# A change to a kernel

A Trainium2 kernel in Tile. Each change is traced through the code before it is run; then its result is given, and at the end why.

## The inputs

From the reference program:

~~~python
D_MODEL = 1024
BATCH = 1
SEQ = 256
DEPTH = 2
HEAD_DIM = 64
N_HEADS_A = 4
N_HEADS_B = 4
N_HEADS_C = 4
N_HEADS_D = 4
N_KV_D = 2
DIFF_DIM = HEAD_DIM // 2
IDX_HEADS = 8
IDX_DIM = 64
TOPK_MAX = 256
WINDOW = 128
BLOCK = 128
D_FF = 4 * D_MODEL
D_PLE = 256
ROPE_THETA = 10000.0
EPS = 1e-6
NEG_INF = -1e30
MIX_WIDTH = (N_HEADS_A + N_HEADS_B + N_HEADS_C + N_HEADS_D) * HEAD_DIM
SPLIT_WIDTHS = (
    N_HEADS_A * HEAD_DIM, N_HEADS_A * HEAD_DIM, N_HEADS_A * HEAD_DIM,
    IDX_HEADS * IDX_DIM, IDX_DIM, IDX_HEADS,
    N_HEADS_B * HEAD_DIM, N_HEADS_B * HEAD_DIM, N_HEADS_B * HEAD_DIM,
    N_HEADS_B,
    N_HEADS_C * HEAD_DIM, N_HEADS_C * HEAD_DIM, N_HEADS_C * HEAD_DIM,
    N_HEADS_D * HEAD_DIM, N_KV_D * HEAD_DIM, N_KV_D * HEAD_DIM,
)
D_IN = sum(SPLIT_WIDTHS)
ATTN_GROUPS = ((128, 1), (512, 4), (2048, 16))
N_GROUPS = len(ATTN_GROUPS)
HEADS_PER_GROUP = 6
N_ATTN_HEADS = N_GROUPS * HEADS_PER_GROUP
ATTN_WIDTH = N_ATTN_HEADS * HEAD_DIM
def setup_inputs(seed=0):
    out = dict(first_inputs(seed))
    for name, value in second_inputs(seed + 1).items():
        if name != "x":
            out[name + "_2"] = value
    return out
def setup_inputs(seed=0):
    import zlib
    import numpy as np
    out = dict(_drawn_inputs(seed))
    spreads = {}
    factors = {'lambda_q2': 5.467,
     'diff_subln': 2.851,
     'norm_pre_mlp': 2.765,
     'norm_post_mlp': 2.983,
     'rel_bias_2': 8.0,
     'b_in_2': 8.0,
     'sinks': 4.735}
    for name, (base, spread) in spreads.items():
        noise = np.random.default_rng([zlib.crc32(name.encode()), seed]).standard_normal(out[name].shape)
        drawn = base * np.exp(spread * noise) if base else spread * noise
        out[name] = __import__('jax').numpy.asarray(drawn.astype(out[name].dtype))
    for name, factor in factors.items():
        out[name] = (out[name] * factor).astype(out[name].dtype)
    return out
~~~

## The kernel

This version passes the check below. Parts that the changes do not touch are left out, as marked.

~~~python
import math
from contextlib import ExitStack, nullcontext
import numpy as np
import concourse.bass as bass
import concourse.tile as tile
from concourse import mybir
from concourse._compat import with_exitstack
F32 = mybir.dt.float32
F32R = mybir.dt.float32r
I32 = mybir.dt.int32
AF = mybir.ActivationFunctionType
ALU = mybir.AluOpType
AX = mybir.AxisListType
P = 128
D = 1024
S = 256
DEPTH = 2
NT = S // P
KT = D // P
# ... lines 20 to 27 left out
TWO_PI = 2.0 * math.pi
# ... lines 29 to 34 left out
GN_EPS = 1e-5
# ... lines 36 to 47 left out
    half = 128
    inv = (10000.0 ** (-np.arange(half, dtype=np.float64) / half)).astype(f)
    ang = (np.arange(S, dtype=f)[None, :] * inv[:, None]).astype(f).astype(np.float64)
# ... lines 51 to 54 left out
    dec = np.where(n >= m, np.exp(lg[None, :, None] * np.maximum(n - m, 0)), 0.0) / 16.0
# ... lines 56 to 68 left out
class Weights:
    def __init__(self, tc, ctx, raw_bufs, part_bufs):
        self.nc = tc.nc
# ... lines 72 to 80 stand in the diff
        parts = []
        for k0 in range(0, nk, per):
            kn = min(per, nk - k0)
            raw = self.raw.tile([P, 1024], F32, name="wraw", tag="wraw")
            nc.sync.dma_start(raw[:, :kn * nc_].rearrange("p (k c) -> p k c", k=kn),
                              w[(kt0 + k0) * P:(kt0 + k0 + kn) * P, c0:c0 + nc_].rearrange("(k p) c -> p k c", p=P))
            hi = self.hi.tile([P, 1024], F32R, name="whi", tag="whi")
# ... lines 88 to 100 stand in the diff
            hi, lo = parts[j]
            return hi[:, r * nc_:(r + 1) * nc_], lo[:, r * nc_:(r + 1) * nc_]
        return get
    def rows(self, w, k0, nk):
        gets = [self.load(w, k, min(2, k0 + nk - k), 0, 1024) for k in range(k0, k0 + nk, 2)]
        return lambda kt: gets[(kt - k0) // 2](kt)
    def cols(self, w, c0, n, nk=KT):
        per = min(nk, 2048 // n)
        gets = [self.load(w, k0, min(per, nk - k0), c0, n) for k0 in range(0, nk, per)]
        return lambda kt: gets[kt // per](kt)
class Net:
    def __init__(self, ctx, tc, a, out):
        self.tc, self.nc, self.a, self.out, self.ctx = tc, tc.nc, a, out, ctx
        pool = lambda name, bufs, **k: ctx.enter_context(tc.tile_pool(name=name, bufs=bufs, **k))
        self.acc = pool("acc", 4, space=bass.MemoryType.PSUM)
        self.at = pool("at", 4, space=bass.MemoryType.PSUM)
        self.keep = pool("keep", 1)
        self.rows = pool("rows", 2)
        self.small = pool("small", 3)
        self.w = Weights(tc, ctx, 4, 6)
# ... lines 121 to 127 stand in the diff
        self.band = {}
        for rows in (64, 32):
            m = self.band[rows] = self.keep.tile([P, P // rows], F32, name=f"band{rows}")
# ... lines 131 to 133 left out
        self.X = [self.keep.tile([P, D], F32, name=f"x{t}") for t in range(NT)]
    def push(self, gen):
        self.side.append(gen)
    def tick(self, n=1, active=2):
        for _ in range(n):
            for gen in self.side[:active]:
                if next(gen, self) is self:
                    self.side.remove(gen)
    def pin(self, ins):
        self.tc.keep_in_program_order(ins)
    def behind(self, first, *then):
        for ins in then:
            if ins.ins.engine == first.ins.engine:
                self.tc.add_manual_dep(ins.ins, first.ins.name, mybir.DependencyInfo(
                    mybir.DependencyClass.NoSync, mybir.DependencyReason.DATA), reason="behind")
# ... lines 149 to 152 left out
    def order(self, ins, first):
        if self.strict and first:
            self.pin(ins)
    def flush(self):
        while self.late:
            self.late.pop(0)()
    def until(self, *gens):
        while any(g in self.side for g in gens):
            self.tick()
    def drain(self):
        while self.side:
# ... lines 164 to 173 stand in the diff
        self.pin(self.nc.gpsimd.dma_start(t, ap.partition_broadcast(P)))
        return t
    def rsqrt(self, v, scale, eps):
# ... lines 177 to 179 left out
        nc.vector.tensor_scalar(y, v, scale, eps, op0=ALU.mult, op1=ALU.add)
        nc.gpsimd.tensor_tensor(y, y, self.mhalf[:, :n], op=ALU.pow)
        return y
    def split(self, src, hi, lo):
# ... lines 184 to 201 stand in the diff
    @staticmethod
    def terms(kts, first):
        kts, n = list(kts), 2 if first else 0
        return [(kt, 0, w) for kt in kts[:n] for w in (0, 1)] + [(kt, 1, 0) for kt in kts[:n]] + \
            [(kt, *m) for kt in kts[n:] for m in ((0, 0), (1, 0), (0, 1))]
    def mm_tok(self, ps, parts, t, kts, get, start=True, stop=True, kbase=0):
        nc = self.nc
        sl = slice(t * P, (t + 1) * P)
        terms = self.terms(kts, start)
        for n, (kt, x, w) in enumerate(terms):
            self.order(nc.tensor.matmul(ps, self.part(parts, kt)[x][:, sl], get(kt + kbase)[w], start=start and n == 0,
                                        stop=stop and n == len(terms) - 1), n == 0)
            if n % 12 == 11 or n == len(terms) - 1:
                self.tick()
    def mm_pair(self, pss, parts, t, kts, get, start=True, stop=True, kbase=0, apart=0):
        nc = self.nc
        sl = slice(t * P, (t + 1) * P)
        kts = list(kts)
        n0 = len(kts) - apart
# ... lines 221 to 223 left out
        for n, (kt, x, w, js) in enumerate(steps):
# ... lines 225 to 231 left out
    def mm_rows(self, pss, parts, get, nk=KT, start=True, first=None, left=3):
# ... lines 233 to 242 left out
    def mm_dim(self, ps, parts, kts, get, c, start=True, stop=True, kbase=0, **kw):
        nc = self.nc
        for n, kt in enumerate(kts):
            xh, xl = self.part(parts, kt)
            wh, wl = get(kt + kbase)
            wh, wl = wh[:, c:c + P], wl[:, c:c + P]
            first, last = start and n == 0, stop and n == len(kts) - 1
            self.order(nc.tensor.matmul(ps, wh, xh, start=first, stop=False, **kw), n == 0)
# ... lines 251 to 256 stand in the diff
            scr = self.wk.tile([P, 512], F32, name="sq", tag="w2")
            ins = self.nc.scalar.activation(scr[:, :s.shape[-1]], s, AF.Square, accum_out=ss[:, j:j + 1])
            if pin:
                self.pin(ins)
        return ss
# ... lines 262 to 266 left out
        ps = self.bank()
# ... lines 268 to 271 left out
    def tr_alone(self, dsts, src, nb, rows=64):
        ps = self.bank()
# ... lines 274 to 278 left out
    def soft(self, t, qs, ks, add, scale, nh, sm, nm, sink=None):
        nc = self.nc
        nk = (t + 1) * P
# ... lines 282 to 304 left out
    def pv(self, t, pr, v, nh, done):
# ... lines 306 to 311 left out
            pt = self.wk.tile([P, 4, P], F32, name="pt", tag="pt")
# ... lines 313 to 317 left out
            for kb in range(t + 1):
                nc.tensor.matmul(po[:, h * 64:(h + 1) * 64], pts[kb][:, h, :], v(kb, h), start=kb == 0, stop=kb == t)
# ... lines 320 to 344 stand in the diff
        for d, o in ((64, 0), (32, 32)):
            h = d // 2
            cs = self.const.tile([P, NT, d], F32, name=f"cs{d}")
            sn = self.const.tile([P, NT, d], F32, name=f"sn{d}")
# ... lines 349 to 355 left out
        lq = self.lq
# ... lines 357 to 375 left out
        cs, sn = self.csr[d][t], self.snr[d][t]
# ... lines 377 to 381 left out
        nc.vector.tensor_tensor(u3, p3, bc(cs), op=ALU.mult)
# ... lines 383 to 387 left out
        rs = self.small.tile([P, 4], F32, name="rsum", tag="rsum")
# ... lines 389 to 391 left out
    def attend(self, t, qT, kT, v, vhead, add, dst, sink=None):
        sm = self.small.tile([P, 4], F32, name="sm", tag="sm")
        nm = self.small.tile([P, 4], F32, name="nm", tag="nm")
        pr = self.soft(t, lambda h: qT[t][:, h % 2, h // 2, :], lambda h: kT[:, h // 2, :(t + 1) * P], add, 0.125, 4,
                       sm, nm, sink)
        yield
        yield from self.pv(t, pr, lambda kb, h: v[kb][:, vhead(h) * 64:vhead(h) * 64 + 64], 4,
                           lambda po: self.finish(po, sm, dst))
    def index(self, t, iqT, ikT, iw, out):
        nc, wk = self.nc, self.wk
        nk = (t + 1) * P
# ... lines 403 to 428 left out
    def chain(self, *gens):
        for g in gens:
            yield from g
    def differ(self, i, t, qT, kT, v, mix):
        nc, wk = self.nc, self.wk
        nk = (t + 1) * P
# ... lines 435 to 440 left out
            nm = self.small.tile([P, 4], F32, name="nm", tag="nm")
# ... lines 442 to 453 left out
        def norm(po):
            o = wk.tile([P, 4, 64], F32, name="oc", tag="sc")
            sq = wk.tile([P, 4, 64], F32, name="ocs", tag="sc")
            p4 = po.rearrange("p (h e) -> p h e", h=4)
            nc.scalar.activation(o, p4, AF.Copy)
            nc.scalar.activation(sq, p4, AF.Square)
            v4 = self.small.tile([P, 4], F32, name="v4", tag="v4")
            nc.vector.tensor_reduce(v4, sq, axis=AX.X, op=ALU.add)
            r4 = self.rsqrt(v4, 1.0 / 64, EPS)
            nc.vector.tensor_tensor(o, o, r4[:, :, None].to_broadcast([P, 4, 64]), op=ALU.mult)
            nc.vector.tensor_tensor(mix[:, 512:768].rearrange("p (h e) -> p h e", h=4), o,
                                    self.subln[:, i, None, :].to_broadcast([P, 4, 64]), op=ALU.mult)
        yield from self.pv(t, df, lambda kb, h: v[kb][:, h * 64:h * 64 + 64], 4, norm)
    def layer1(self, i, xT):
        nc, a, wk, X = self.nc, self.a, self.wk, self.X
        w_in = a["w_in"][i]
        rstd = [None] * NT
        self.csr, self.snr = {64: [], 32: []}, {64: [], 32: []}
        def scale(t):
            rstd[t] = self.rsqrt(self.total(self.ssq[t]), 1.0 / D, EPS)
            for d in (64, 32):
                for src, dst in ((self.cs, self.csr), (self.sn, self.snr)):
                    m = wk.tile([P, d], F32, name=f"cr{d}", tag=f"cr{d}")
# ... lines 477 to 495 stand in the diff
            nc.scalar.activation(o, ps, AF.Copy, scale=rstd[t])
            return o
        def roped(tag, pss, n, d):
            res = []
            for t in range(NT):
                o = wk.tile([P, 512 if n == 512 else 256], F32, name=tag, tag=tag)[:, :n]
                self.rope(o, pss[t], d, t)
                res.append(o)
            return res
        def q_alone(q, rows=64):
# ... lines 506 to 508 left out
        def qT_kT(q, k):
            kT = wk.tile([P, 2, S], F32, name="kT", tag="kT")
            qT = []
            for t in range(NT):
                if q:
                    qT += q_alone(q[t])
                self.tr_heads(kT, k[t], t, 2)
# ... lines 516 to 527 stand in the diff
        for t in range(NT):
            ik2 = wk.tile([P, 2, 64], F32, name="ik2", tag="rq")
            nc.vector.tensor_copy(ik2, ik[t][:, None, :].to_broadcast([P, 2, 64]))
# ... lines 531 to 535 left out
        sel = [None] * NT
        for t in range(NT):
            self.push(self.index(t, iqT, ikT, iw[t], sel))
# ... lines 539 to 556 stand in the diff
            z = self.small.tile([P, 4], F32, name="bz", tag="bz")
# ... lines 558 to 567 left out
        ps = proj(1608, 512)
# ... lines 569 to 571 left out
        def att_b():
# ... lines 573 to 578 left out
            dec = [wk.tile([P, 4, (t + 1) * P], F32, name="dec", tag=f"df{t}") for t in range(NT)]
# ... lines 580 to 593 left out
            yield
            for t in range(NT):
# ... lines 596 to 606 stand in the diff
        _, kTc = qT_kT(None, ck)
        gen_c = [self.differ(i, t, lambda t: q_alone(cq[t], 32), kTc, vc, mix[t]) for t in range(NT)]
        for gen in gen_c:
            self.push(gen)
        ps = proj(2892, 512)
# ... lines 612 to 620 left out
        get = self.w.rows(a["w_out"][i], 0, KT)
        pss = [[self.bank(self.acc) for _ in range(2)] for _ in range(NT)]
# ... lines 623 to 629 left out
        for gen in gen_d:
# ... lines 631 to 637 stand in the diff
        self.until(gen_c[0], gen_d[0])
        self.transpose_in(mix[0][:, 512:], mT, 0, 4, 4)
        self.mm_pair(pss[0], mT, 0, range(4, 6), get, start=False, stop=False)
        self.mm_pair(pss[1], mT, 1, range(2), get, stop=False)
        self.mm_pair(pss[0], mT, 0, range(6, 8), get, start=False, apart=2)
# ... lines 643 to 649 stand in the diff
        def norm(t):
            ss = self.square_sum(pss[t])
            u = wk.tile([P, D], F32, name="u", tag="w4")
            for j in range(2):
                sl = slice(j * 512, (j + 1) * 512)
                nc.vector.tensor_tensor(u[:, sl], pss[t][j], gboth[:, sl], op=ALU.mult)
            r = self.rsqrt(self.total(ss), 1.0 / D, EPS)
            for j in range(2):
# ... lines 658 to 671 stand in the diff
        self.mm_pair(pss[1], mT, 1, range(4, 6), get, start=False, stop=False)
        norm(0)
# ... lines 674 to 680 stand in the diff
            self.w.pinned = True
            first.append(self.w.load(a["w_mlp_up"][i], 0, 4, 512, 512))
            self.w.pinned = False
        def up(f):
# ... lines 685 to 690 left out
            if f == 0:
                ps = [self.bank() for _ in range(NT)]
                def relu2(t):
                    r = wk.tile([P, 512], F32, name="rlu", tag="w2")
                    nc.scalar.activation(r, ps[t], AF.Relu)
                    self.pin(nc.vector.tensor_tensor(r, ps[t], r, op=ALU.mult))
                    self.transpose_in(r, rT, t, 4)
                for t in range(NT):
# ... lines 699 to 716 stand in the diff
        self.pin(nc.gpsimd.dma_start(pin, a["p"][i, 0].rearrange("(t p) d -> p t d", p=P)))
# ... lines 718 to 736 left out
        get = self.w.rows(a["w_mlp_down"][i], 4 * NG - 8, 8)
        xT = self.new_parts(KT)
# ... lines 739 to 757 left out
        self.strict = False
# ... lines 759 to 767 left out
        get = self.w.rows(a["w_ple_gate"][i], 0, KT)
# ... lines 769 to 772 left out
        pss = [[self.bank(self.acc) for _ in range(2)] for _ in range(NT)]
# ... lines 774 to 780 left out
        self.ssq = [None] * NT
# ... lines 782 to 795 left out
        self.mm_rows(pss, xT, get, first=lambda: gated(0), left=2)
        self.late.append(lambda: gated(1))
# ... lines 798 to 837 stand in the diff
                 df0=1, df1=1)
        with self.tc.tile_pool(name="const1", bufs=1) as self.const, Tags(self.tc, "wk1", b) as self.wk:
            xT = self.begin()
            for i in range(depth):
                xT = self.layer1(i, xT)
# ... lines 843 to 850 left out
        tiles = [self.wk.tile([32, 2, 384], F32, name="bk", tag="w4") for _ in range(3)]
# ... lines 852 to 870 left out
        for j, ps in enumerate(halves):
# ... lines 872 to 886 left out
        nk = (t + 1) * P
# ... lines 888 to 894 left out
        nc, wk = self.nc, self.wk
        lse = self.small.tile([P, 3, 6], F32, name="lse", tag="lse")
        nc.scalar.activation(lse, sm, AF.Ln)
        nc.vector.tensor_tensor(lse, lse, nm, op=ALU.subtract)
# ... lines 899 to 916 left out
    def layer2(self, l, xT):
        nc, a, wk, X = self.nc, self.a, self.wk, self.X
        w_in, b_in = a["w_in_2"][l], a["b_in_2"][l]
        QA, KA, VA, QR, KR, VR, GR, GA, GB = 0, 1152, 2304, 3456, 4480, 5504, 7552, 9600, 10624
        NB = 11648 // P
        btmp = wk.tile([NB, P], F32, name="btmp", tag="sc")
        nc.gpsimd.dma_start(btmp[:, :P], b_in.rearrange("(c p) -> c p", p=P))
        ps = self.bank()
        nc.tensor.transpose(ps[:, :NB], btmp, self.ident[:NB, :NB])
        bT = wk.tile([P, NB], F32, name="bT", tag="bT")
        nc.vector.tensor_copy(bT, ps[:, :NB])
        bias = lambda c: bT[:, c // P:c // P + 1]
# ... lines 929 to 943 stand in the diff
        nms = [self.small.tile([P, 3, 6], F32, name="nms", tag="nms") for _ in range(NT)]
        for g in range(N_GROUPS):
            br = wk.tile([P, 512], F32, name="bva", tag="bv")[:, :384]
            nc.gpsimd.dma_start(br, b_in[VA + 384 * g:VA + 384 * (g + 1)].partition_broadcast(P))
            tab = wk.tile([P, 6, S], F32, name="tab", tag="tab")
# ... lines 949 to 959 left out
                o = wk.tile([P, 512], F32, name="va", tag="v")[:, :384]
# ... lines 961 to 963 left out
            kT = wk.tile([P, 3, S], F32, name="kaT", tag="kaT")
# ... lines 965 to 967 left out
                og[g][t] = wk.tile([P, 6, 64], F32, name="og", tag="og")
# ... lines 969 to 974 left out
        cs, sn = self.retcs[:, 0, :], self.retcs[:, 1, :]
        def ret_qk(h):
            r = R[h]
            r["dec"] = wk.tile([P, S], F32, name="dec", tag="dec")
            nc.gpsimd.dma_start(r["dec"], a["decay"][:, h, :])
            r["bv"] = wk.tile([P, 512], F32, name="bvr", tag="bv")
# ... lines 981 to 997 stand in the diff
        def ret_v(h):
# ... lines 999 to 1005 left out
                nc.vector.tensor_tensor(o, ps, r["bv"], op=ALU.add)
# ... lines 1007 to 1018 left out
                        s = wk.tile([P, S], F32, name="sc", tag="sc")
                        nc.vector.tensor_tensor(s[:, :n], ps[:, :n], r["dec"][:, :n], op=ALU.mult)
# ... lines 1021 to 1030 left out
                        nc.tensor.matmul(ps, r["sc"][kb][x][:, (t - kb) * P:(t - kb + 1) * P], r["v"][kb][w],
                                         start=kb == x == w == 0, stop=kb == t and w == 1)
# ... lines 1033 to 1039 left out
                y = wk.tile([P, 512], F32, name="yr", tag="yr")
                nc.scalar.activation(y, ps, AF.Identity, scale=rs, bias=nb)
                r["y"].append(y)
        def ret_gate(h):
            r = R[h]
# ... lines 1045 to 1057 stand in the diff
                    nc.tensor.transpose(ps[:, j * P:(j + 1) * P], r["y"][t][:, j * P:(j + 1) * P], self.ident)
                z = wk.tile([P, 4, P], F32, name="yz", tag="pt")
# ... lines 1060 to 1081 left out
        mT = self.new_parts(KT)
        wap = a["w_attn_proj_2"][l]
        for c2 in range(4):
# ... lines 1085 to 1103 stand in the diff
            nc.vector.tensor_tensor(flat(1), rp[c2], flat(1), op=ALU.mult)
            nc.vector.tensor_tensor(flat(0), flat(0), flat(1), op=ALU.add)
            self.split(s[:, 0], hi[:, k0:k0 + 2, :], lo[:, k0:k0 + 2, :])
        g1, b1 = self.row(a["ln1_g_2"][l]), self.row(a["ln1_b_2"][l])
        get = self.w.rows(a["w_out_2"][l], 0, KT)
        pss = [[self.bank(self.acc) for _ in range(2)] for _ in range(NT)]
        hT = self.new_parts(KT)
# ... lines 1111 to 1115 left out
        self.mm_rows(pss, mT, get, first=lambda: ln1(0))
        self.late.append(lambda: ln1(1))
        starts = list(range(0, D_FF_2, 512))
        def ff(f0):
# ... lines 1120 to 1128 stand in the diff
                for t, j, k0, k1 in ((0, 0, 0, 8), (0, 1, 0, 4), (1, 0, 0, 8), (0, 1, 4, 8), (1, 1, 0, 8)):
                    self.mm_tok(pss[t][j], hT, t, range(k0, k1), gets[j], k0 == 0, k1 == 8)
# ... lines 1131 to 1133 left out
                    s = wk.tile([P, 512], F32, name="fs", tag="yr")
# ... lines 1135 to 1137 left out
                silu(0)
                self.late.append(lambda: silu(1))
# ... lines 1140 to 1154 stand in the diff
        accs = [[self.bank(self.acc) for _ in range(2)] for _ in range(NT)]
        g2, b2 = self.row(a["ln2_g_2"][l]), self.row(a["ln2_b_2"][l])
# ... lines 1157 to 1164 left out
        k0 = starts[-2] // P
        nk = D_FF_2 // P - k0
        get = self.w.rows(wd, k0, nk)
# ... lines 1168 to 1176 left out
        def ln2(t):
            with self.after(self.z):
                self.z.append(self.layer_norm(t, accs[t], g2, b2, lambda j: after(t, j)))
        self.mm_rows(accs, prev + cur, lambda kt: get(k0 + kt), nk, start=False, first=lambda: ln2(0))
# ... lines 1181 to 1187 stand in the diff
            self.qaT = self.wk.tile([P, 6, S], F32, name="qaT", tag="qaT")
            self.nc.gpsimd.memset(self.qaT, 0.0)
            for l in range(depth):
                xT = self.layer2(l, xT)
            self.flush()
    def run(self, d1=DEPTH, d2=DEPTH):
        with self.tc.tile_pool(name="parts", bufs=5) as self.parts, \
# ... lines 1195 to 1205 left out
    def tile(self, shape, dtype, name, tag):
        return self.pool.tile(shape, dtype, name=name, tag=tag, bufs=self.bufs[tag])
# ... lines 1208 to 1238 left out
~~~

## The check

Each version is built for the chip and then run in the instruction-level simulator with its race detector on. The run must end, and the outputs must be finite and agree with the reference within bounds. A version can fail by a data race, a semaphore race, a deadlock, NaN or inf, wrong values, a read of memory that it has not written, or a refusal by the build. The simulator fills memory that was never written with NaN and refuses most reads of bytes that still belong to an earlier tile. Tile gives a tile its slot at its first write; tiles of one tag take their slots in the order in which the code first writes them, while other ready work may be reordered; a deadlock over slots is found when the kernel is built.

## Change 1, to the kernel above

~~~diff
--- before.py
+++ after.py
@@ -72,9 +72,7 @@
         self.raw = ctx.enter_context(tc.tile_pool(name="wraw", bufs=raw_bufs))
         self.hi = ctx.enter_context(tc.tile_pool(name="whi", bufs=part_bufs))
         self.lo = ctx.enter_context(tc.tile_pool(name="wlo", bufs=part_bufs))
-        self.lo_engines, self.next = [tc.nc.vector], []
-        self.tc, self.pinned, self.made = tc, False, []
-        self.n = 0
+        self.tc, self.pinned, self.made, self.his = tc, False, [], []
     def load(self, w, kt0, nk, c0, nc_):
         nc = self.nc
         per = max(1, min(nk, 1024 // nc_))
@@ -88,13 +86,13 @@
             lo = self.lo.tile([P, 1024], F32R, name="wlo", tag="wlo")
             n = kn * nc_
             src = raw[:, :n]
-            nc.scalar.activation(hi[:, :n], src, AF.Copy)
-            eng = self.next.pop(0) if self.next else self.lo_engines[self.n % len(self.lo_engines)]
-            self.n += 1
-            ins = eng.tensor_tensor(lo[:, :n], src, hi[:, :n].bitcast(F32), op=ALU.subtract)
+            first = nc.scalar.activation(hi[:, :n], src, AF.Copy)
+            ins = nc.vector.tensor_tensor(lo[:, :n], src, hi[:, :n].bitcast(F32), op=ALU.subtract)
             if self.pinned:
+                self.tc.keep_in_program_order(first)
                 self.tc.keep_in_program_order(ins)
             self.made.append(ins)
+            self.his.append(first)
             parts.append((hi, lo))
         def get(kt):
             j, r = divmod(kt - kt0, per)
@@ -121,7 +119,7 @@
         self.side = []
         self.z = []
         self.late = []
-        self.strict = False
+        self.strict, self.early = False, True
         self.ident = self.keep.tile([P, P], F32, name="ident")
         self.mhalf = self.keep.tile([P, 4], F32, name="mhalf")
         self.nc.gpsimd.memset(self.mhalf, -0.5)
@@ -164,10 +162,10 @@
             self.tick()
     def bank(self, pool=None):
         return (pool or self.at).tile([P, 512], F32, name="bank", tag="bank")
-    def load_const(self, key):
+    def load_const(self, key, queue=None):
         src = self.a[key]
         t = self.const.tile(list(src.shape), F32, name="c_" + key, tag="c_" + key)
-        self.nc.gpsimd.dma_start(t, src)
+        (queue or self.nc.gpsimd).dma_start(t, src)
         return t
     def row(self, ap):
         t = self.rows.tile([P, D], F32, name="row", tag="row")
@@ -184,18 +182,18 @@
         self.nc.scalar.activation(hi, src, AF.Copy)
         self.nc.vector.tensor_tensor(lo, src, hi.bitcast(F32), op=ALU.subtract)
     def new_parts(self, nk, pool=None):
-        pool = pool or self.parts
-        return [tuple(pool.tile([P, 4, S], F32R, name=n, tag=n) for n in ("phi", "plo")) for _ in range(0, nk, 4)]
+        tiles = [(pool or self.parts).tile([P, 4, 2, S], F32R, name="phl", tag="phl") for _ in range(0, nk, 4)]
+        return [(t[:, :, 0, :], t[:, :, 1, :], t) for t in tiles]
     @staticmethod
     def part(parts, kt):
-        hi, lo = parts[kt // 4]
+        hi, lo, _ = parts[kt // 4]
         return hi[:, kt % 4, :], lo[:, kt % 4, :]
     def transpose_in(self, src, parts, t, n, k0=0):
         nc = self.nc
         ps = self.bank()
         for j in range(n):
             nc.tensor.transpose(ps[:, j * P:(j + 1) * P], src[:, j * P:(j + 1) * P], self.ident)
-        hi, lo = parts[k0 // 4]
+        hi, lo, _ = parts[k0 // 4]
         v = ps[:, :n * P].rearrange("p (k c) -> p k c", k=n)
         k0 %= 4
         self.split(v, hi[:, k0:k0 + n, t * P:(t + 1) * P], lo[:, k0:k0 + n, t * P:(t + 1) * P])
@@ -251,6 +249,24 @@
             nc.tensor.matmul(ps, wh, xl, start=False, stop=False, **kw)
             nc.tensor.matmul(ps, wl, xh, start=False, stop=last, **kw)
         self.tick()
+    def mm_wide(self, ps, parts, kts, get, c):
+        nc = self.nc
+        flat = ps.rearrange("p a s -> p (a s)")
+        for n, kt in enumerate(kts):
+            both = parts[kt // 4][2][:, kt % 4].rearrange("p a s -> p (a s)")
+            self.order(nc.tensor.matmul(flat, get(kt)[0][:, c:c + P], both, start=n == 0, stop=False), n == 0)
+        for n, kt in enumerate(kts):
+            nc.tensor.matmul(ps[:, 0], get(kt)[1][:, c:c + P], self.part(parts, kt)[0], start=False,
+                             stop=n == len(kts) - 1)
+        self.tick()
+    def wide(self, pool=None):
+        return self.bank(pool).rearrange("p (a s) -> p a s", a=2)
+    def both(self, dst, ps, b=None):
+        if b is None:
+            self.nc.scalar.activation(dst, ps[:, 1], AF.Copy)
+        else:
+            self.nc.scalar.activation(dst, ps[:, 1], AF.Identity, bias=b)
+        self.nc.vector.tensor_tensor(dst, ps[:, 0], dst, op=ALU.add)
     def square_sum(self, srcs, pin=False):
         ss = self.small.tile([P, len(srcs)], F32, name="ss", tag="ss")
         for j, s in enumerate(srcs):
@@ -320,25 +336,23 @@
         done(po[:, :nh * 64])
     def setup1(self):
         nc = self.nc
-        freq, pos_i = self.freq, self.pos_i
-        pos = self.const.tile([P, NT], F32, name="pos")
-        self.pin(nc.vector.tensor_copy(pos, pos_i))
+        freq, pos = self.freq, self.pos
         n = 48
         ang = self.wk.tile([P, 2, NT, n], F32, name="ang", tag="sc")
         for t in range(NT):
-            nc.vector.tensor_scalar(ang[:, 0, t], freq, pos[:, t:t + 1], None, op0=ALU.mult)
+            self.pin(nc.vector.tensor_scalar(ang[:, 0, t], freq, pos[:, t:t + 1], None, op0=ALU.mult))
         k = self.const.tile([P, NT, n], F32, name="turns")
         magic = 1.5 * 2.0 ** 23
-        nc.vector.tensor_scalar(k, ang[:, 0], 1.0 / TWO_PI, magic, op0=ALU.mult, op1=ALU.add)
-        nc.vector.tensor_scalar(k, k, magic, None, op0=ALU.subtract)
+        self.pin(nc.vector.tensor_scalar(k, ang[:, 0], 1.0 / TWO_PI, magic, op0=ALU.mult, op1=ALU.add))
+        self.pin(nc.vector.tensor_scalar(k, k, magic, None, op0=ALU.subtract))
         c1 = 6.28125
         c2 = float(np.float32(np.round((TWO_PI - c1) * 2 ** 20) / 2 ** 20))
         c3 = float(np.float32(TWO_PI - c1 - c2))
         for c in (c1, c2, c3):
-            nc.vector.scalar_tensor_tensor(ang[:, 0], k, -c, ang[:, 0], op0=ALU.mult, op1=ALU.add)
-        nc.vector.tensor_scalar(k, ang[:, 0], math.pi / 2, -TWO_PI, op0=ALU.is_gt, op1=ALU.mult)
-        nc.vector.scalar_tensor_tensor(ang[:, 1], ang[:, 0], math.pi / 2, k, op0=ALU.add, op1=ALU.add)
-        nc.vector.tensor_scalar(ang, ang, math.pi, -math.pi, op0=ALU.min, op1=ALU.max)
+            self.pin(nc.vector.scalar_tensor_tensor(ang[:, 0], k, -c, ang[:, 0], op0=ALU.mult, op1=ALU.add))
+        self.pin(nc.vector.tensor_scalar(k, ang[:, 0], math.pi / 2, -TWO_PI, op0=ALU.is_gt, op1=ALU.mult))
+        self.pin(nc.vector.scalar_tensor_tensor(ang[:, 1], ang[:, 0], math.pi / 2, k, op0=ALU.add, op1=ALU.add))
+        self.pin(nc.vector.tensor_scalar(ang, ang, math.pi, -math.pi, op0=ALU.min, op1=ALU.max))
         sc = self.wk.tile([P, 2, NT, n], F32, name="sincos", tag="sc")
         nc.scalar.activation(sc, ang, AF.Sin)
         self.cs, self.sn = {}, {}
@@ -477,19 +491,22 @@
                     nc.vector.tensor_scalar(m, src[d][:, t, :], rstd[t], None, op0=ALU.mult)
                     dst[d].append(m)
         if i == 0:
-            self.late.append(self.setup1)
-            self.late.append(lambda: scale(0))
+            self.late += [lambda: scale(0), lambda: scale(1), self.constants]
         else:
             scale(0)
-        self.late.append(lambda: scale(1))
-        def proj(c0, n):
-            get = self.w.cols(w_in, c0, n)
+            self.late.append(lambda: scale(1))
+        def proj(c0, n, get=None):
+            get = get or self.w.cols(w_in, c0, n)
             res = []
             for t in range(NT):
                 ps = self.bank(self.acc)[:, :n]
-                self.mm_tok(ps, xT, t, range(KT), get)
+                n0 = 6 if self.early else KT
+                self.mm_tok(ps, xT, t, range(n0), get, stop=n0 == KT)
+                self.flush()
+                if n0 < KT:
+                    self.mm_tok(ps, xT, t, range(n0, KT), get, start=False)
+                self.early = False
                 res.append(ps)
-                self.flush()
             return res
         def keep(tag, ps, n, t):
             o = wk.tile([P, 256], F32, name=tag, tag=tag)[:, :n]
@@ -516,12 +533,12 @@
             return qT, kT
         mix = [wk.tile([P, D], F32, name="mix", tag="mix") for _ in range(NT)]
         each = lambda f: [f(t) for t in range(NT)]
-        ps = proj(768, 512)
+        ps = proj(768, 512, self.first if i == 0 else None)
         iq = roped("w2", ps, 512, 64)
         iqT = [wk.tile([P, 4, S], F32, name="iqT", tag="w4") for _ in range(2)]
         for t in range(NT):
             self.tr_alone(lambda r: iqT[r][:, :, t * P:(t + 1) * P], iq[t], 4)
-        ps = proj(1280, 328)
+        ps = proj(1280, 328, self.second if i == 0 else None)
         ik = roped("rq", [p[:, :64] for p in ps], 64, 64)
         ikT = wk.tile([P, 1, S], F32, name="ikT", tag="ikT")
         iw, bq = [], []
@@ -539,18 +556,6 @@
         if i == 0:
             self.setup1b()
         self.pin(nc.scalar.preload_act_table_set("natural_log_exp_and_others"))
-        self.w.lo_engines = [nc.vector, nc.gpsimd]
-        ps = proj(0, 512)
-        q = roped("rq", [p[:, :256] for p in ps], 256, 64)
-        k = roped("rk", [p[:, 256:] for p in ps], 256, 64)
-        qTa, kTa = qT_kT(q, k)
-        ps = proj(512, 256)
-        va = each(lambda t: keep("v", ps[t], 256, t))
-        def att_a(t):
-            yield from self.attend(t, qTa, kTa, va, lambda h: h, lambda h: sel[t][:, :(t + 1) * P], mix[t][:, 0:256])
-        gen_a = self.chain(*each(att_a))
-        self.push(gen_a)
-        self.w.lo_engines = [nc.gpsimd]
         ps = proj(2120, 260)
         nlf = []
         for t in range(NT):
@@ -596,11 +601,23 @@
                 yield from self.attend(t, qTb, kTb, vb, lambda h: h, lambda h: dec[t][:, h, :], mix[t][:, 256:512])
                 yield
                 if t == 0:
-                    self.transpose_in(mix[t][:, :512], mT, t, 4)
+                    self.transpose_in(mix[t][:, 256:512], mT, t, 2, 2)
         mT = self.new_parts(KT)
         gen_b = att_b()
         self.push(gen_b)
-        self.w.lo_engines = [nc.vector]
+        ps = proj(0, 512)
+        q = roped("rq", [p[:, :256] for p in ps], 256, 64)
+        k = roped("rk", [p[:, 256:] for p in ps], 256, 64)
+        qTa, kTa = qT_kT(q, k)
+        ps = proj(512, 256)
+        va = each(lambda t: keep("v", ps[t], 256, t))
+        def att_a(t):
+            yield from self.attend(t, qTa, kTa, va, lambda h: h, lambda h: sel[t][:, :(t + 1) * P], mix[t][:, 0:256])
+            if t == 0:
+                yield
+                self.transpose_in(mix[t][:, :256], mT, t, 2)
+        gen_a = self.chain(*each(att_a))
+        self.push(gen_a)
         ps = proj(2380, 512)
         ck = roped("rk", [p[:, :256] for p in ps], 256, 32)
         vc = each(lambda t: keep("v", ps[t][:, 256:], 256, t))
@@ -631,7 +648,7 @@
             self.push(gen)
         gmlp = self.row(a["norm_pre_mlp"][i])
         gboth = self.row(a["norm_post_mix"][i])
-        nc.gpsimd.tensor_tensor(gboth, gboth, gmlp, op=ALU.mult)
+        self.pin(nc.vector.tensor_tensor(gboth, gboth, gmlp, op=ALU.mult))
         self.transpose_in(mix[1][:, :512], mT, 1, 4)
         self.side.sort(key=lambda gen: gen in (gen_c[1], gen_d[1]))
         self.mm_pair(pss[0], mT, 0, range(1, 4), get, start=False, stop=False)
@@ -643,7 +660,7 @@
         xg = []
         def gain(t):
             o = wk.tile([P, D], F32, name="xg", tag="mix")
-            nc.gpsimd.tensor_tensor(o, X[t], gmlp, op=ALU.mult)
+            nc.vector.tensor_tensor(o, X[t], gmlp, op=ALU.mult)
             xg.append(o)
         gain(0)
         hT = self.new_parts(KT)
@@ -658,14 +675,15 @@
                 sl = slice(j * 512, (j + 1) * 512)
                 nc.vector.scalar_tensor_tensor(xg[t][:, sl], u[:, sl], r, xg[t][:, sl], op0=ALU.mult, op1=ALU.add)
                 self.transpose_in(xg[t][:, sl], hT, t, 4, 4 * j)
+            us[t], rs[t] = u, r
+        def update(t):
+            u = us[t]
             for j in range(2):
                 sl = slice(j * 512, (j + 1) * 512)
-                self.pin(nc.scalar.activation(u[:, sl], pss[t][j], AF.Copy, scale=r))
-            us[t] = u
-        def update(t):
-            self.pin(nc.gpsimd.tensor_tensor(us[t], us[t], gpost, op=ALU.mult))
-            nc.gpsimd.tensor_tensor(X[t], X[t], us[t], op=ALU.add)
-        us = [None] * NT
+                self.pin(nc.vector.scalar_tensor_tensor(u[:, sl], pss[t][j], rs[t], gpost[:, sl], op0=ALU.mult,
+                                                        op1=ALU.mult))
+            self.pin(nc.vector.tensor_tensor(X[t], X[t], u, op=ALU.add))
+        us, rs = [None] * NT, [None] * NT
         self.mm_pair(pss[1], mT, 1, range(2, 4), get, start=False, stop=False)
         self.drain()
         self.transpose_in(mix[1][:, 512:], mT, 1, 4, 4)
@@ -674,7 +692,7 @@
         self.mm_pair(pss[1], mT, 1, range(6, 8), get, start=False, apart=2)
         gain(1)
         gpost = self.row(a["norm_post_mix"][i])
-        self.late += [lambda: norm(1), lambda: ahead(), lambda: update(0), lambda: update(1)]
+        self.late += [lambda: norm(1), lambda: ahead()]
         NG = D_FF // 512
         first = []
         def ahead():
@@ -699,18 +717,18 @@
                     self.mm_tok(ps[t], hT, t, range(KT), get)
                     self.flush()
                 relu2(0)
-                self.late.append(lambda: relu2(1))
+                self.late += [lambda: relu2(1), lambda: update(0), lambda: update(1)]
                 return rT
-            hi, lo = rT[0]
+            hi, lo, _ = rT[0]
             for c in (0, 2):
-                ps = self.bank()
+                r = wk.tile([P, 2, S], F32, name="rlu", tag="w2")
                 for e in range(2):
-                    self.mm_dim(ps[:, e * S:(e + 1) * S], hT, range(KT), get, (c + e) * P)
+                    ps = self.wide()
+                    self.mm_wide(ps, hT, range(KT), get, (c + e) * P)
                     self.flush()
-                r = wk.tile([P, 2, S], F32, name="rlu", tag="w2")
+                    self.both(r[:, e], ps)
                 rf = r.rearrange("p e c -> p (e c)")
-                nc.scalar.activation(rf, ps, AF.Relu)
-                nc.vector.tensor_tensor(rf, ps, rf, op=ALU.mult)
+                nc.vector.scalar_tensor_tensor(rf, rf, 0.0, rf, op0=ALU.max, op1=ALU.mult)
                 self.split(r, hi[:, c:c + 2, :], lo[:, c:c + 2, :])
             return rT
         pin = wk.tile([P, NT, D_PLE], F32, name="pin", tag="w2")
@@ -798,40 +816,73 @@
         return nT
     def begin(self):
         nc = self.nc
-        g = self.rows.tile([P, D], F32, name="row", tag="row")
         half = [slice(0, 512), slice(512, 1024)]
-        nc.gpsimd.dma_start(self.ident, self.a["ident"])
-        self.pos_i = self.const.tile([P, NT], I32, name="pos_i")
-        nc.gpsimd.dma_start(self.pos_i, self.a["positions"].rearrange("o (t p) -> p (o t)", p=P))
-        self.freq = self.load_const("freq")
+        nc.scalar.dma_start(self.ident, self.a["ident"])
+        gr = self.wk.tile([KT, P], F32, name="gr", tag="w2")
+        nc.scalar.dma_start(gr, self.a["norm_pre_mix"][0].rearrange("(k p) -> k p", p=P))
+        pos_i = self.wk.tile([NT, P], I32, name="pos_i", tag="rq")
+        nc.scalar.dma_start(pos_i, self.a["positions"].rearrange("o (t p) -> (o t) p", p=P))
+        self.freq = self.load_const("freq", nc.scalar)
         def load(t):
             for sl in half:
                 nc.sync.dma_start(self.X[t][:, sl], self.a["x"][0, t * P:(t + 1) * P, sl])
+        def constants():
+            self.lq = self.wk.tile([P, DEPTH, 4, 32], F32, name="lq", tag="sc")
+            q = lambda dst, src: self.pin(nc.gpsimd.dma_start(dst, src))
+            self.causal, self.upper, self.window = [self.const.tile([P, 2 * P], F32, name="c_" + k)
+                                                    for k in ("causal", "upper", "window")]
+            self.subln = self.const.tile([P, DEPTH, 64], F32, name="subln")
+            self.bfor, self.sink = [self.const.tile([P, DEPTH, 4], F32, name=k) for k in ("bfor", "sink")]
+            for j, nm in enumerate(("lambda_q1", "lambda_k1", "lambda_q2", "lambda_k2")):
+                q(self.lq[:, :, j, :], self.a[nm].partition_broadcast(P))
+            q(self.causal, self.a["causal"])
+            q(self.subln, self.a["diff_subln"].partition_broadcast(P))
+            q(self.bfor, self.a["b_forget"].partition_broadcast(P))
+            q(self.sink, self.a["sinks"].partition_broadcast(P))
+            q(self.upper, self.a["upper"])
+            q(self.window, self.a["window"])
         load(0)
-        for sl in half:
-            nc.scalar.dma_start(g[:, sl], self.a["norm_pre_mix"][0, sl].partition_broadcast(P))
-        self.lq = self.wk.tile([P, DEPTH, 4, 32], F32, name="lq", tag="sc")
-        for j, nm in enumerate(("lambda_q1", "lambda_k1", "lambda_q2", "lambda_k2")):
-            nc.gpsimd.dma_start(self.lq[:, :, j, :], self.a[nm].partition_broadcast(P))
-        self.subln = self.const.tile([P, DEPTH, 64], F32, name="subln")
-        nc.gpsimd.dma_start(self.subln, self.a["diff_subln"].partition_broadcast(P))
-        self.causal = self.load_const("causal")
-        self.bfor = self.const.tile([P, DEPTH, 4], F32, name="bfor")
-        nc.gpsimd.dma_start(self.bfor, self.a["b_forget"].partition_broadcast(P))
-        self.sink = self.const.tile([P, DEPTH, 4], F32, name="sink")
-        nc.gpsimd.dma_start(self.sink, self.a["sinks"].partition_broadcast(P))
-        self.upper = self.load_const("upper")
-        self.window = self.load_const("window")
         xT = self.new_parts(KT)
         self.ssq = [None] * NT
-        def take(t):
-            for j, sl in enumerate(half):
-                s = self.wk.tile([P, 512], F32, name="xg", tag="w2")
-                nc.vector.tensor_tensor(s, self.X[t][:, sl], g[:, sl], op=ALU.mult)
-                self.transpose_in(s, xT, t, 4, 4 * j)
-            self.ssq[t] = self.square_sum([self.X[t][:, sl] for sl in half])
-        take(0)
-        self.late += [lambda: load(1), lambda: take(1)]
+        pos_f = self.wk.tile([NT, P], F32, name="pos_f", tag="rk")
+        nc.vector.tensor_copy(pos_f, pos_i)
+        ps = self.bank()
+        nc.tensor.transpose(ps[:, :KT], gr, self.ident[:KT, :KT])
+        nc.tensor.transpose(ps[:, KT:KT + NT], pos_f, self.ident[:NT, :NT])
+        cols = self.const.tile([P, KT + NT], F32, name="cols")
+        nc.vector.tensor_copy(cols, ps[:, :KT + NT])
+        gT, self.pos = cols[:, :KT], cols[:, KT:]
+        def take(t, j):
+            ps = self.bank()
+            for k in range(4):
+                self.pin(nc.tensor.transpose(ps[:, k * P:(k + 1) * P],
+                                             self.X[t][:, (4 * j + k) * P:(4 * j + k + 1) * P], self.ident))
+            hi, lo, _ = xT[j]
+            ts = slice(t * P, (t + 1) * P)
+            s = self.wk.tile([P, 4, P], F32, name="xg", tag="w2")
+            self.pin(nc.vector.tensor_tensor(s, ps.rearrange("p (k c) -> p k c", k=4),
+                                             gT[:, 4 * j:4 * j + 4, None].to_broadcast([P, 4, P]), op=ALU.mult))
+            self.taken = (nc.scalar.activation(hi[:, :, ts], s, AF.Copy),
+                          nc.vector.tensor_tensor(lo[:, :, ts], s, hi[:, :, ts].bitcast(F32), op=ALU.subtract))
+            for ins in self.taken:
+                self.pin(ins)
+        def squares(t):
+            self.ssq[t] = self.square_sum([self.X[t][:, sl] for sl in half], True)
+        w, gets = self.a["w_in"][0], []
+        self.w.pinned = True
+        for j, ks in ((0, (0,)), (1, (2, 4, 6))):
+            take(0, j)
+            gets += [self.w.load(w, k, 2, 768, 512) for k in ks]
+        self.w.pinned = False
+        self.first = lambda kt: gets[kt // 2](kt)
+        def second():
+            n = len(self.w.made)
+            self.second = self.w.cols(w, 1280, 328)
+            self.behind(self.taken[0], *self.w.his[n:])
+            self.behind(self.taken[1], *self.w.made[n:])
+        self.late += [lambda: load(1), lambda: take(1, 0), lambda: take(1, 1), self.setup1, second, lambda: squares(0),
+                      lambda: squares(1)]
+        self.constants = constants
         return xT
     def block1(self, depth=DEPTH):
         b = dict(w2=5, w4=3, sc=4, rq=4, rk=4, bq=2, bk=2, v=5, cr64=4, cr32=4, qT=5, kT=2, mix=2, ikT=1, pt=2,
@@ -929,15 +980,15 @@
         def dim_cols(c0, dst, alone=False):
             get = self.w.cols(w_in, c0, 384)
             for j in range(3):
-                ps = self.bank(self.acc)[:, :S]
-                self.mm_dim(ps, xT, range(KT), get, j * P)
+                ps = self.wide(self.acc)
+                self.mm_wide(ps, xT, range(KT), get, j * P)
                 b = bias(c0 + j * P)
                 if alone:
                     for r in range(2):
                         rs = slice(64 * r, 64 * r + 64)
-                        nc.scalar.activation(dst[rs, 2 * j + r, :], ps[rs], AF.Identity, bias=b[rs])
+                        self.both(dst[rs, 2 * j + r, :], ps[rs], b[rs])
                 else:
-                    nc.scalar.activation(dst[:, j, :], ps, AF.Identity, bias=b)
+                    self.both(dst[:, j, :], ps, b)
         self.pin(nc.scalar.preload_act_table_set("natural_log_exp_and_others"))
         og = [[None] * NT for _ in range(N_GROUPS)]
         sms = [self.small.tile([P, 3, 6], F32, name="sms", tag="sms") for _ in range(NT)]
@@ -981,17 +1032,17 @@
             nc.gpsimd.dma_start(r["bv"], b_in[VR + 512 * h:VR + 512 * (h + 1)].partition_broadcast(P))
             for key, c0 in (("q", QR), ("k", KR)):
                 get = self.w.cols(w_in, c0 + 256 * h, 256)
-                ps = self.bank()
-                b = [bias(c0 + 256 * h + j * P) for j in range(2)]
+                z = wk.tile([P, 2, S], F32, name="roz", tag="pt")
                 for j in range(2):
-                    self.mm_dim(ps[:, j * S:(j + 1) * S], xT, range(KT), get, j * P)
-                z = [ps[:, j * S:(j + 1) * S] for j in range(2)]
+                    ps = self.wide()
+                    self.mm_wide(ps, xT, range(KT), get, j * P)
+                    self.both(z[:, j], ps, bias(c0 + 256 * h + j * P))
                 o = wk.tile([P, 2, S], F32, name="rot", tag="rot")
                 u = wk.tile([P, 2, S], F32, name="rou", tag="pt")
-                nc.vector.scalar_tensor_tensor(o[:, 0, :], z[0], b[0], cs, op0=ALU.add, op1=ALU.mult)
-                nc.vector.scalar_tensor_tensor(u[:, 0, :], z[1], b[1], sn, op0=ALU.add, op1=ALU.mult)
-                nc.vector.scalar_tensor_tensor(o[:, 1, :], z[0], b[0], sn, op0=ALU.add, op1=ALU.mult)
-                nc.vector.scalar_tensor_tensor(u[:, 1, :], z[1], b[1], cs, op0=ALU.add, op1=ALU.mult)
+                nc.vector.tensor_tensor(o[:, 0, :], z[:, 0], cs, op=ALU.mult)
+                nc.vector.tensor_tensor(u[:, 0, :], z[:, 1], sn, op=ALU.mult)
+                nc.vector.tensor_tensor(o[:, 1, :], z[:, 0], sn, op=ALU.mult)
+                nc.vector.tensor_tensor(u[:, 1, :], z[:, 1], cs, op=ALU.mult)
                 nc.vector.tensor_tensor(o[:, 0, :], o[:, 0, :], u[:, 0, :], op=ALU.subtract)
                 nc.vector.tensor_tensor(o[:, 1, :], o[:, 1, :], u[:, 1, :], op=ALU.add)
                 r[key] = o
@@ -1045,13 +1096,15 @@
             r["g"] = wk.tile([P, 4, S], F32, name="sgr", tag="sgr")
             get = self.w.cols(w_in, GR + 512 * h, 512)
             for j in range(4):
-                ps = self.bank()[:, :S]
-                self.mm_dim(ps, xT, range(KT), get, j * P)
-                nc.scalar.activation(r["g"][:, j, :], ps, AF.Silu, bias=bias(GR + 512 * h + j * P))
+                ps = self.wide()
+                self.mm_wide(ps, xT, range(KT), get, j * P)
+                self.both(r["g"][:, j, :], ps, bias(GR + 512 * h + j * P))
+            for j in (0, 2):
+                nc.scalar.activation(r["g"][:, j:j + 2, :], r["g"][:, j:j + 2, :], AF.Silu)
         def ret_gated(h):
             r = R[h]
             r["yb"] = self.new_parts(4, wk)
-            hi, lo = r["yb"][0]
+            hi, lo, _ = r["yb"][0]
             for t in range(NT):
                 ps = self.bank()
                 for j in range(4):
@@ -1085,19 +1138,18 @@
             s = wk.tile([P, 2, 2, S], F32, name="gate", tag="w4")
             for n, c0 in enumerate((GA, GB)):
                 get = self.w.cols(w_in, c0 + 256 * c2, 256)
-                ps = self.bank()
                 for j in range(2):
-                    self.mm_dim(ps[:, j * S:(j + 1) * S], xT, range(KT), get, j * P)
-                for j in range(2):
-                    nc.scalar.activation(s[:, n, j, :], ps[:, j * S:(j + 1) * S], AF.Sigmoid,
-                                         bias=bias(c0 + 256 * c2 + j * P))
+                    ps = self.wide()
+                    self.mm_wide(ps, xT, range(KT), get, j * P)
+                    self.both(s[:, n, j, :], ps, bias(c0 + 256 * c2 + j * P))
+                nc.scalar.activation(s[:, n], s[:, n], AF.Sigmoid)
             if c2 == 0:
                 ret_proj(RET_HEADS - 1)
             gp = self.w.load(wap, 0, 3, 256 * c2, 256)
             ps = self.bank()
             for j in range(2):
                 self.mm_dim(ps[:, j * S:(j + 1) * S], yT, range(3), gp, j * P)
-            hi, lo = mT[c2 // 2]
+            hi, lo, _ = mT[c2 // 2]
             k0 = 2 * (c2 % 2)
             flat = lambda n: s[:, n].rearrange("p j c -> p (j c)")
             nc.vector.tensor_tensor(flat(0), ps, flat(0), op=ALU.mult)
@@ -1120,9 +1172,8 @@
             n = min(512, D_FF_2 - f0)
             load = lambda c0, n: [self.w.cols(a[w][l], c0, n) for w in ("w_ffn_gate_2", "w_ffn_up_2")]
             rT = self.new_parts(4, wk)
-            hi, lo = rT[0]
+            hi, lo, _ = rT[0]
             if f0 == 0:
-                self.w.next = [nc.vector] * 3 + [nc.gpsimd]
                 gets = load(0, n)
                 self.behind(z[0], *self.made(6))
                 pss = [[self.bank() for _ in range(2)] for _ in range(NT)]
@@ -1140,15 +1191,16 @@
             else:
                 for c in range(0, n // P, 2):
                     gets = load(f0 + c * P, 256)
-                    ps = [self.bank() for _ in range(2)]
-                    for j in range(2):
+                    s, u = [wk.tile([P, 2, S], F32, name="fs", tag="yr") for _ in range(2)]
+                    for j, o in enumerate((s, u)):
                         for e in range(2):
-                            self.mm_dim(ps[j][:, e * S:(e + 1) * S], hT, range(KT), gets[j], e * P)
+                            ps = self.wide()
+                            self.mm_wide(ps, hT, range(KT), gets[j], e * P)
                             self.flush()
-                    s = wk.tile([P, 2, S], F32, name="fs", tag="yr")
-                    sf = s.rearrange("p e c -> p (e c)")
-                    nc.scalar.activation(sf, ps[0], AF.Silu)
-                    nc.vector.tensor_tensor(sf, sf, ps[1], op=ALU.mult)
+                            self.both(o[:, e], ps)
+                        if j == 0:
+                            nc.scalar.activation(s, s, AF.Silu)
+                    nc.vector.tensor_tensor(s, s, u, op=ALU.mult)
                     self.split(s, hi[:, c:c + 2, :], lo[:, c:c + 2, :])
             return rT
         prev = ff(0)
@@ -1181,7 +1233,7 @@
         self.late.append(lambda: ln2(1))
         return nT
     def block2(self, xT, depth=DEPTH):
-        b = dict(v=4, bv=1, tab=1, qaT=1, kaT=1, og=6, w4=2, pt=2, rot=3, dec=1, sc=3, yr=2, sgr=1, bT=1, retcs=1, phi=2, plo=2)
+        b = dict(v=4, bv=1, tab=1, qaT=1, kaT=1, og=6, w4=2, pt=2, rot=3, dec=1, sc=3, yr=2, sgr=1, bT=1, retcs=1, phl=2)
         with Tags(self.tc, "wk2", b) as self.wk:
             self.retcs = self.wk.tile([P, 2, S], F32, name="retcs", tag="retcs")
             self.nc.gpsimd.dma_start(self.retcs, self.a["retcs"])
~~~

### Trace

1. Hunks in order.
- `Weights`: `lo_engines`, `next` and `n` go. Every lo part is made on Vector, and `his` records the hi copies.
- `early` flag; `load_const` gains a queue.
- `new_parts`: one `[P,4,2,S]` tile, tag `phl`, replaces `phi` and `plo`. Unpacking becomes triple.
- `mm_wide`, `wide`, `both`: a full 512-column bank holds wh·xh plus wl·xh in half 0 and wh·xl in half 1.
- `setup1`: pins, and `pos` comes from `self.pos`.
- `layer1`: late order, split first `proj`, part A moved after B, and `mT` filled by halves.
- `gboth`, `gain` and `update` move to Vector; `update` is postponed and reads `pss` and `rs`.
- `up`, `dim_cols`, `ret_qk`, `ret_gate`, gates and `ff` use `mm_wide`/`both`.
- `begin`: transposes X before the gain, loads weights early, constants late.
- `block2`: `phl=2`.

2. Space for the parts. Before, `phi` and `plo` took 4*256*4 = 4096 bytes each. With 5 buffers that is 2*5*4096 = 40960 bytes. Now `phl` is 8192 bytes, times 5 = 40960. In `wk2` the old 2+2 slots took 16384 bytes and `phl=2` takes 16384. No growth. `block1`'s dictionary names neither old tag, so no lookup there changes in the printed lines.

3. `mm_wide` by hand. `parts[kt // 4][2][:, kt % 4]` is `[P,2,S]`, contiguous, so it flattens to 512 columns. kt=0 has `start=True` over the entire bank. kt=1..7 accumulate. The second loop adds wl·xh into `ps[:, 0]` with `start=False`, on columns whose bits are set. Half 0 + half 1 = wh·xh + wh·xl + wl·xh, the same three terms as `mm_dim`. 512 fp32 columns are one 2 KiB bank, the limit that the Trainium skill's PSUM page gives.

4. Is half 1 readable, given that its matmuls all have `stop=False`? That page states that `last_mm` behaves as 0x0 and that a synchronised read in mid-group is allowed. The last matmul with stop lies in the same tile. On the chip the value is right. A separate check on open groups is not shown.

5. `both`: Scalar writes `dst` from `ps[:, 1]`, then Vector adds `ps[:, 0]` and `dst`. There is one PSUM input, as VectorE requires. The two engines touch one bank, but Vector reads the `dst` written by Scalar, so they are ordered. With `alone`, `ps[rs]`, `dst[rs]` and `b[rs]` start at the same partition, 0 or 64. The bias enters once.

6. `begin`. `gr` `[8,128]` and `pos_f` `[2,128]` are transposed into columns 0..7 and 8..9, and `cols` copies those ten. `gT` column k holds gains k*128+p. `take(t, j)` puts block 4j+k in column group k and multiplies by `gT[:, 4j+k]`, so kt matches. `pos[:, t]` is position t*128+p, as the old rearrange gave. `ident` is loaded before its reads. `gr`, `pos_i` and `pos_f` use known tags.

7. Late list in layer 0: load(1), take(1,0), take(1,1), setup1, second, squares(0), squares(1), scale(0), scale(1), constants. scale reads `cs` (setup1) and `ssq` (squares), both earlier. The first `proj` runs kts 0..5 for t=0, flushes, then kts 6 and 7 with `start=False`. t=1 comes after that flush, so it runs after `take(1, ...)`. `self.second` is set by that flush before `proj(1280, 328, self.second ...)` evaluates it. `causal`, `lq`, `bfor` and `sink` are created there, before index and `setup1b`.

8. Do the early weight parts deadlock? First makes 4 parts of 1024 columns. `cols(w, 1280, 328)` gives per=6, then 3+3 and 2, so 3 parts: 7 in total against 6 hi slots. The seventh hi waits for the part of kts 0,1, read last by t=1's matmuls, which are emitted later. Those need `take(1, ...)`, emitted before `second`, the first four parts, and an acc bank, of which four exist. They need neither squares nor scale. Even if the pinned squares stand behind the seventh copy, no cycle closes.

9. Constants: `causal`, `upper` and `window` now have a fixed `[P, 2 * P]`, where the source's shape was copied before. Their host shapes are left out, so this stays open.

10. Order of A and B. The side list is now index0, index1, gen_b, gen_a. With `active=2`, gen_a starts only when both index generators or one of them and gen_b are gone, so `sel[0]` is set when it starts. `mT` halves: B writes groups 2,3 from columns 256:512, and A writes 0,1 from 0:256. `mT` is made before both run. Whether A has ended before `mix[1][:, :512]` is transposed depends on an `until` in left-out lines.

11. Slots `v=5`: vb0 vb1 va0 va1 vc0, and vc1 waits for vb0. Before, it waited for va0. `kT=2` gives the same picture. The roles swap, and B is earlier in the side list. No cycle is visible.

12. Postponed `update`. It reads all four acc banks after up(0), which uses the `at` banks. `self.late += [lambda: relu2(1), lambda: update(0), lambda: update(1)]` is flushed after the first `mm_wide` of up(1). `u` holds two of three `w4` slots, and `rs` two small tiles. `gpost` takes gmlp's slot, whose last reader gain(1) is emitted before. u = pss*r*gpost is the old value, and X is updated after both gains have read it.

13. `up`: r = x, then max(r,0)*r is the square of relu. `ff`: s and u take both `yr` slots, and silu(1)'s tile is written in the flush before s is first written. Silu and Sigmoid are applied after bias and sum, in place, so the values hold.

14. `ret_qk`: `roz` and `rou` share `pt`, 2 slots. Alone they fit: z, u, then the next z after release. z now lives across the `self.tick()` of the second `mm_wide`. Could a `pv` of t=1 fall between? It would need two `pt` tiles while z holds one, and z's release needs u: a slot cycle. Whether windowed attention generators are still in the side list there is in left-out lines. The printed lines show no push in layer 2, so this is a possibility, not a finding.

15. Values in `ret_qk`: z already holds the bias, so z0*cs - z1*sn and z0*sn + z1*cs match the old forms.

16. Weighing. No printed line gives a wrong value, an illegal operand or an unordered access. The riskiest new access is z's long hold on `pt` (a deadlock if a `pv` of t=1 falls beside it). After it come the fixed constant shapes and the hidden `until`. The riskiest wide access is the read of `ps[:, 1]`: the kt=0 `start` writes all 512 columns, and the open-group doubt of step 4 remains. The forecast is a pass, with deadlock as the main alternative.

Verdict before the run: it passes the check (chance of passing: 64 in 100).

### Result

The version passed the check. It also gave the right result on a Trainium2 chip.

## Why change 1 passed

A near version produced NaN or inf:

~~~text
NonfiniteError: bank_991 has 32768 nan elements, 50%
~~~

From that version to this one:

~~~diff
--- before.py
+++ after.py
@@ -602,5 +602,5 @@
                 yield
                 if t == 0:
-                    self.transpose_in(mix[t][:, :512], mT, t, 4)
+                    self.transpose_in(mix[t][:, 256:512], mT, t, 2, 2)
         mT = self.new_parts(KT)
         gen_b = att_b()
@@ -614,4 +614,7 @@
         def att_a(t):
             yield from self.attend(t, qTa, kTa, va, lambda h: h, lambda h: sel[t][:, :(t + 1) * P], mix[t][:, 0:256])
+            if t == 0:
+                yield
+                self.transpose_in(mix[t][:, :256], mT, t, 2)
         gen_a = self.chain(*each(att_a))
         self.push(gen_a)
~~~

The place most easily broken is the hand-over from `mix[0]` to `mT` after head group B was moved ahead of group A. `gen_b` is now pushed before `gen_a`, and A's projection, which makes `qTa`, `kTa` and `va`, stands between the two pushes. When B finishes t=0, it has written `mix[0][:, 256:512]`, but nothing makes A's `mix[0][:, 0:256]` exist yet. The passing version has B read only its own part, `self.transpose_in(mix[t][:, 256:512], mT, t, 2, 2)`, into `mT` groups 2 and 3. A's generator transposes `mix[t][:, :256]` into groups 0 and 1 after its own `attend`.

The near version keeps `self.transpose_in(mix[t][:, :512], mT, t, 4)` in B. Four 128-column blocks fill a `[P, 512]` bank of 65536 elements. The two blocks from unwritten columns give 2*128*128 = 32768, the 50% in the message. That the bank is this one is likely, since the message names no instruction. The deciding rule is the check's: memory that was never written holds NaN.

In the passing kernel before the change, `self.push(gen_a)` stood before `self.push(gen_b)`, so A's columns were written before B's four-block transpose. On a chip the near version would likely transpose whatever bytes were there (not run).

The trace in hindsight. The forecast was right, but its reasons only partly met the real risk. Step 10 set down the two halves of `mT` correctly, yet never asked what B's old four-block transpose would read once A came later. Step 16 instead ranked z's hold on `pt` first.

Step 10 also overreaches: "so `sel[0]` is set when it starts". Its own alternative, one index generator and `gen_b` gone, would allow index0 to be the one left. The printed lines do not close that.

The other recounted numbers hold: 40960 and 16384 bytes, seven parts against six slots, and the three product terms.

The result settles the `pt` doubt of step 14, the constant shapes of step 9, the open-group doubt of step 4 and the hidden `until` of step 10, all of which rested on left-out lines or unseen checks.

To carry over. When two generators that fill parts of one tile are swapped, check every transpose or read that spans both parts: each must cover only columns whose writer has already been emitted.
